# A change to a kernel

A Trainium2 kernel in raw Bass. Each change is traced through the code before it is run; then its result is given, and at the end why.

## The inputs

From the reference program:

~~~python
D_MODEL = 1024
BATCH = 1
SEQ = 2048
DEPTH = 1
HEAD_DIM = 64
FOX_HEADS = 8
FOX_WIDTH = FOX_HEADS * HEAD_DIM
DIFF_HEADS = 4
DIFF_V_DIM = 2 * HEAD_DIM
DIFF_WIDTH = DIFF_HEADS * DIFF_V_DIM
DIFF_QK_WIDTH = DIFF_HEADS * 2 * HEAD_DIM
MIX_WIDTH = FOX_WIDTH + DIFF_WIDTH
D_FF = 4 * D_MODEL
Q_BLOCK = 128
RMS_EPS = 1e-6
FORGET_BIAS_INIT = 3.0
LAMBDA_INIT_STD = 0.1
IN_SPLITS = (FOX_WIDTH, FOX_WIDTH, FOX_WIDTH, FOX_HEADS, DIFF_QK_WIDTH, DIFF_QK_WIDTH, DIFF_WIDTH)
IN_COLS = sum(IN_SPLITS)
kernel_name = "hybrid_fox_diffattn_block"
_drawn_inputs = setup_inputs
def setup_inputs(seed: int = 0) -> dict:
    key = jax.random.key(seed)
    ks = jax.random.split(key, 16)
    f32 = jnp.float32
    def gain(k, n):
        return 1.0 + 0.02 * jax.random.normal(k, (DEPTH, n), f32)
    return {
        "x": jax.random.normal(ks[0], (BATCH, SEQ, D_MODEL), f32),
        "g_pre_mix": gain(ks[1], D_MODEL),
        "w_in": jax.random.normal(ks[2], (DEPTH, D_MODEL, IN_COLS), f32) * D_MODEL ** -0.5,
        "b_forget": FORGET_BIAS_INIT + 0.1 * jax.random.normal(ks[3], (DEPTH, FOX_HEADS), f32),
        "lambda_q1": LAMBDA_INIT_STD * jax.random.normal(ks[4], (DEPTH, HEAD_DIM), f32),
        "lambda_k1": LAMBDA_INIT_STD * jax.random.normal(ks[5], (DEPTH, HEAD_DIM), f32),
        "lambda_q2": LAMBDA_INIT_STD * jax.random.normal(ks[6], (DEPTH, HEAD_DIM), f32),
        "lambda_k2": LAMBDA_INIT_STD * jax.random.normal(ks[7], (DEPTH, HEAD_DIM), f32),
        "g_subln": gain(ks[8], DIFF_V_DIM),
        "w_out": jax.random.normal(ks[9], (DEPTH, MIX_WIDTH, D_MODEL), f32) * MIX_WIDTH ** -0.5,
        "g_post_mix": gain(ks[10], D_MODEL),
        "g_pre_mlp": gain(ks[11], D_MODEL),
        "w_up": jax.random.normal(ks[12], (DEPTH, D_MODEL, D_FF), f32) * D_MODEL ** -0.5,
        "w_down": jax.random.normal(ks[13], (DEPTH, D_FF, D_MODEL), f32) * D_FF ** -0.5,
        "g_post_mlp": gain(ks[14], D_MODEL),
    }
def setup_inputs(seed=0):
    import zlib
    import numpy as np
    out = dict(_drawn_inputs(seed))
    spreads = {}
    factors = {'b_forget': 23.312,
     'g_subln': 3.849,
     'g_post_mix': 10.567,
     'g_pre_mlp': 37.481,
     'g_post_mlp': 60.904}
    for name, (base, spread) in spreads.items():
        noise = np.random.default_rng([zlib.crc32(name.encode()), seed]).standard_normal(out[name].shape)
        drawn = base * np.exp(spread * noise) if base else spread * noise
        out[name] = __import__('jax').numpy.asarray(drawn.astype(out[name].dtype))
    for name, factor in factors.items():
        out[name] = (out[name] * factor).astype(out[name].dtype)
    return out
~~~

## The kernel

This version passes the check below. Parts that the changes do not touch are left out, as marked.

~~~python
from collections import defaultdict, namedtuple
from contextlib import ExitStack
import concourse.bass as bass
from concourse import mybir
F32 = mybir.dt.float32
F32R = mybir.dt.float32r
ALU = mybir.AluOpType
ACT = mybir.ActivationFunctionType
AX = mybir.AxisListType
P = 128
D = 1024
S = 2048
KT = D // P
# ... lines 14 to 21 left out
FOX, DIFF = 0, 1
# ... lines 23 to 29 left out
    def sb(self, name, shape, dt=F32):
        return self.ctx.enter_context(self.nc.sbuf_tensor(f"{self.stage}_{name}", shape, dt))
    def ps(self, name, shape):
        return self.ctx.enter_context(self.nc.psum_tensor(f"{self.stage}_{name}", shape, F32))
    def sem(self, name):
        return self.ctx.enter_context(self.nc.semaphore(f"{self.stage}_{name}"))
# ... lines 36 to 48 left out
    for m, (what, n, rb) in enumerate(names):
# ... lines 50 to 55 left out
    last = {}
    for m, job in enumerate(jobs):
        last[job.what, job.n] = m
# ... lines 59 to 78 left out
def project(nc, x, g_pre_mix, w_in, b_forget, qk, vals, q_rows, k_rows):
# ... lines 80 to 83 left out
    OR = 4
# ... lines 85 to 91 left out
    before = {}
    on_bank = {}
    for m, job in enumerate(jobs):
        before[m] = on_bank.get(job.bank)
# ... lines 96 to 104 left out
        for n, part in enumerate(parts):
# ... lines 106 to 109 left out
    with ExitStack() as ctx:
        r = Room(nc, ctx, "pj")
        ident = r.sb("ident", [P, P])
# ... lines 113 to 170 left out
        def pair(t):
# ... lines 172 to 185 left out
        def split_to(z):
# ... lines 187 to 189 left out
            cols = slice(n * P, (n + 1) * P)
            return v_hi[:, :, cols], v_lo[:, :, cols]
        @block.sync
        def _(sp):
# ... lines 194 to 204 left out
            sp.dma_start(gain[:, :], g_pre_mix[0:1, :].to_broadcast([P, D])).then_inc(gain_loaded, 16)
# ... lines 206 to 227 left out
        def _(pool):
            def scale_row(t):
# ... lines 230 to 232 left out
                pool.tensor_tensor(rstd[:, t:t + 1], ms[:, t:t + 1], power[:, :], ALU.pow).then_inc(rstd_step, 1)
            def split_lo(z):
                hi, lo = split_to(z)
                pool.wait_ge(w_hi_ready, z + 1)
                pool.tensor_tensor(lo, raw[:, z % 2], f32(hi), ALU.subtract).then_inc(w_ready, 1)
            def segments(rows, h0, h1, k):
                return rows[k, h0:h1, :].rearrange("h (s j) -> (h s) j", j=SEG)
            pool.memset(ident[:, :], 0.0).then_inc(const_ready, 1)
# ... lines 241 to 278 left out
            for rows, k, src in ((q_rows, 1, zeros), (q_rows, 2, ones), (q_rows, 3, zeros),
                                 (k_rows, 0, negs), (k_rows, 1, zeros), (k_rows, 3, zeros)):
                pool.dma_start(segments(rows, H, H + D4, k), src[0:D4 * SEGS, :]).then_inc(rows_stored, 16)
            for rows, k, src in ((q_rows, 2, negs), (q_rows, 3, negs), (k_rows, 0, ones), (k_rows, 1, ones)):
                pool.dma_start(segments(rows, 0, H, k), src[:, :]).then_inc(rows_stored, 16)
            for piece in range(2, len(pieces)):
                if pieces[piece][0] == "val0" and pieces[piece][1] == 0:
                    for k, src, step in ((0, c_hi, GATES - 1), (1, c_lo, GATES)):
                        pool.wait_ge(gate_step, step)
                        pool.dma_start(segments(q_rows, 0, H, k), f32(src[:, :])).then_inc(rows_stored, 16)
                        pool.dma_start(segments(k_rows, 0, H, k + 2), f32(src[:, :])).then_inc(rows_stored, 16)
                split_lo(piece)
        @block.scalar
        def _(act):
# ... lines 293 to 299 left out
            def split_hi(z):
# ... lines 301 to 306 left out
                elif what == "val1":
                    act.wait_ge(multiplied, last_job["val", FOX] + 1)
                hi, _ = split_to(z)
                act.activation(hi, raw[:, z % 2], ACT.Copy).then_inc(w_hi_ready, 1)
            def store(job):
                act.wait_ge(evacuated, jobs.index(job) + 1)
                src = f32(out_sb[:, job.out % OR, :])
                if job.what == "logit":
                    act.dma_start(logits[:, :, job.rb * 512:(job.rb + 1) * 512].rearrange("z h n -> (z h) n"),
                                  src[0:2 * H, 0:512]).then_inc(stored[job.out % OR], 16)
                elif job.what == "qk":
                    act.dma_start(qk[job.n, :, :, job.rb * 512:(job.rb + 1) * 512].rearrange("z p n -> p z n"),
                                  src.rearrange("p (z n) -> p z n", z=2)).then_inc(stored[job.out % OR], 16)
                else:
                    act.dma_start(vals[job.n, :, job.rb * P:(job.rb + 1) * P, :].rearrange("i p c -> p i c"),
                                  src.rearrange("p (i c) -> p i c", c=256)).then_inc(stored[job.out % OR], 16)
# ... lines 323 to 327 left out
            for what, m, lo, hi in sequence:
                if what == "flip":
                    act.wait_ge(flipped, m + 1)
                    act.activation(h_hi[:, :, bass.ts(m, P)], pair(m), ACT.Copy).then_inc(h_hi_ready, 1)
# ... lines 332 to 359 left out
        def _(dve):
            def normalise(t):
# ... lines 362 to 364 left out
                dve.scalar_tensor_tensor(out=xn[:, t % 2, :], in0=xin[:, t % XR, :], scalar=rstd[:, t:t + 1],
                                         in1=gain[:, :], op0=ALU.mult, op1=ALU.mult).then_inc(xn_ready, 1)
# ... lines 367 to 427 left out
        def _(pe):
            pe.wait_ge(const_ready, 4)
            for what, m, lo, hi in sequence:
# ... lines 431 to 473 left out
                if hi == KT:
                    last.then_inc(multiplied, 1)
PROB_COLUMNS = 141 * 128
PRING = 4
# ... lines 478 to 484 stand in the diff
Turn = namedtuple("Turn", "n b j off end")
def attention_blocks():
    blocks, qb = [], 0
    for u in range(8):
        kind, i = u % 2, u // 2
        order = (0, 1, 2, 3) if kind == FOX else (1, 3, 2, 0)
        for J in order:
# ... lines 492 to 495 left out
def attention_scores(blocks):
    scores = []
    for b in blocks:
        for a in (3, 2, 1, 0):
            keys = (4 * b.J + a + 1) * P
            parts = 2 if keys > 1024 else 1
            for s in ((b.s,) if b.kind == FOX else (0, 1)):
                for part in range(parts):
                    lo = 1024 * part
# ... lines 505 to 515 left out
    places, former, owner, at = {}, {}, [None] * (PROB_COLUMNS // P), 0
# ... lines 517 to 526 left out
class Walk:
    def __init__(self):
        self.steps, self.number, self.lines = [], {}, {}
    def step(self, what, arg, engine, holds, urgency, after=(), result=None, line=None):
        n = len(self.steps)
        self.number[what, arg] = n
        line = (engine, line or what)
        after = [self.number[a] for a in after if a is not None]
        self.steps.append((what, arg, engine, holds, holds if result is None else result, urgency, after,
                           self.lines.get(line)))
        self.lines[line] = n
    def order(self):
        count = len(self.steps)
        missing, followers, heirs = [0] * count, defaultdict(list), {}
        for n, (_, _, _, _, _, _, after, ahead) in enumerate(self.steps):
# ... lines 542 to 555 left out
        while events:
# ... lines 557 to 560 left out
            for engine, waiting in able.items():
# ... lines 562 to 564 left out
                waiting.remove(n)
                what, arg, _, holds, result, _, _, _ = self.steps[n]
                begun.append((what, arg))
                free[engine] = now + holds
                events.setdefault(now + holds, [])
                events.setdefault(now + result + 0.05, []).append(n)
                if n in heirs:
                    lift(heirs[n])
# ... lines 573 to 581 stand in the diff
    walk = Walk()
    by_block, turns_of, parts_of = defaultdict(list), defaultdict(list), defaultdict(list)
    last_score, last_pv, last_q, q_blocks = {}, {}, {}, {}
    for b in blocks:
        q_blocks.setdefault(b.qb, b)
    for sc in scores:
        by_block[sc.b].append(sc)
        parts_of[sc.b, sc.a, sc.s].append(sc)
        last_q[blocks[sc.b].qb] = sc
        for p in pieces_of(sc):
            last_score[blocks[sc.b].u, p] = sc
    for t in turns:
        turns_of[t.b].append(t)
# ... lines 595 to 601 stand in the diff
            loaded.add((what, arg))
            walk.step(what, arg, "SP", holds, urgency, after, holds + 4, line=(what, arg))
    def load_piece(what, u, p, urgency):
        held = u - (2 if p < 2 else 1)
        user, last = ("score", last_score) if what == "load_k" else ("pv", last_pv)
        load(what, (u, p), urgency, [(user, last[held, p])] if held >= 0 else ())
    def variance(b, urgency):
        before = diffs.index(b) - 1
        walk.step("var", b, "PE", 0.25, urgency, [("o_sq", b), ring[-TRING]], 0.45, line="ring")
        walk.step("o_var", b, "DVE", 0.2, urgency,
# ... lines 612 to 626 stand in the diff
        for k, sc in enumerate(ahead):
            at = b.n - 1 + SPREAD * k / len(ahead) - LEAD - (EARLY if not fox and b.J == 3 else 0)
            parts, two, keys = parts_of[b.n, sc.a, sc.s], sc.parts == 2, sc.lo + sc.width
            for p in pieces_of(sc):
                load_piece("load_k", b.u, p, b.n - 2)
            walk.step("score", sc, "PE", 0.00089 * sc.width + 0.03, at + RUSH["score"],
# ... lines 633 to 646 left out
                after.append(("mix", tiles[-3]) if len(tiles) > 2 else None)
            walk.step("exp", sc, "ACT", 0.49 + 0.00083 * sc.width, at + RUSH["exp"], after)
            if sc.part and (fox or sc.s == 0):
                walk.step("fix", (b.n, sc.a), "POOL", 2.0, at + RUSH["fix"], [("corr", sc), ("exp", parts[0])])
            if not fox and sc.s == 1 and sc.part == sc.parts - 1:
                walk.step("chain", (b.n, sc.a), "DVE", 0.9 if two else 0.36, at + RUSH["chain"],
                          [("exp", sc), ("corr", sc) if two else None])
# ... lines 654 to 669 stand in the diff
                after = [("exp", sc) for sc in ahead] + [("fix", (b.n, a)) for a in range(4) if low]
            else:
                after = [("mix", (b.n, a)) for a in range(4)]
            after.append(ring[-TRING] if len(ring) >= TRING else None)
            ring.append(("lo", t))
            load_piece("load_v", b.u, t.j // 4, b.n - 1)
            walk.step("turn", t, "PE", 0.0012 * width, at + RUSH["turn"], after, 0.0012 * width + 0.17, line="ring")
            walk.step("hi", t, "ACT", 0.2 + 0.00083 * width, at + RUSH["hi"],
                      [("turn", t), ("pv", turns[t.n - PRING]) if t.n >= PRING else None])
            walk.step("lo", t, "DVE", 0.16 + 0.00104 * width, at + RUSH["lo"], [("hi", t)], line="ring")
            cost = (0.0009 if fox else 0.00135) * width
# ... lines 681 to 688 stand in the diff
        else:
            d = diffs.index(b)
# ... lines 691 to 700 stand in the diff
    scores = attention_scores(blocks)
    turns = attention_turns(blocks)
# ... lines 703 to 715 stand in the diff
    last_score = {sc.b: sc for sc in scores}
    top_no = {sc.g: n for n, sc in enumerate(sc for sc in scores if sc.part == 1)}
    fix_no = {at: n + 1 for n, at in enumerate((sc.b, sc.a) for sc in scores
                                              if sc.part == 1 and (blocks[sc.b].kind == FOX or sc.s == 0))}
    tile_no, chain_done, mix_done = {}, {}, {}
    chains, mixes = 0, {True: 0, False: 0}
    for sc in scores:
# ... lines 723 to 737 left out
    with ExitStack() as ctx:
# ... lines 739 to 742 left out
        q2 = r.sb("q2", [P, 2, 2, 512], F32R)
        v_sb = r.sb("v_sb", [P, 6, 4, 256], F32R)
        probs = r.sb("probs", [P, PROB_COLUMNS])
        probs1 = r.sb("probs1", [P, 2, S])
# ... lines 747 to 753 stand in the diff
        ident = f32(ident_r[:, :])
        mask_q = r.sb("mask_q", [P, P], F32R)
        mean = r.sb("mean", [P, 1])
        half_power = r.sb("half_power", [P, 4])
        inverse = r.sb("inverse", [P, 4])
        nmax = r.sb("nmax", [P, SETS, 4, 2, 2])
        rsum = r.sb("rsum", [P, SETS, 4, 2, 2])
        top = r.sb("top", [P, SETS, 4, 2])
# ... lines 762 to 768 stand in the diff
        nlam = r.sb("nlam", [P, 1])
        gsub = r.sb("gsub", [P, 1])
        made = o_sq[:, 0:2 * P].rearrange("p (a n) -> p a n", n=P)
        lam_in = o_sq[:, 2 * P:4 * P].rearrange("p (a d) -> p a d", d=HD)
        ps_s = r.ps("ps_s", [P, 2, 1024])
        ps_t = r.ps("ps_t", [P, TRING, 512])
# ... lines 775 to 786 left out
        exped = r.sem("exped")
        fixed = r.sem("fixed")
        chained = r.sem("chained")
        mixed = r.sem("mixed")
# ... lines 791 to 805 stand in the diff
        block = ctx.enter_context(nc.Block())
        def tile(sc):
            at = places[sc.b, sc.a] + sc.lo
            return probs[:, at:at + sc.width]
# ... lines 810 to 816 left out
        def _(sp):
            for what, arg in steps:
                if what == "load_k":
                    u, p = arg
                    kind, i, n = u % 2, u // 2, k_slot(u, p)
                    held = u - (2 if p < 2 else 1)
                    if held >= 0:
                        sp.wait_ge(scored, max(sc.g for sc in scores if blocks[sc.b].u == held
# ... lines 825 to 827 left out
                    cols = slice(512 * p, 512 * p + 512)
                    src = qk[(4 if kind == FOX else 12) + i, :, :, cols].rearrange("z (s r) n -> z r s n", s=2)
                    sp.dma_start(f32(k1[0:64, n]), src[0]).then_inc(k_loaded[n], 16)
                    sp.dma_start(f32(k1[64:P, n]), src[0]).then_inc(k_loaded[n], 16)
                    sp.dma_start(f32(k2[64:P, n]), src[1]).then_inc(k_loaded[n], 16)
                    if kind == FOX:
                        sp.dma_start(f32(k2[0:4, n]), k_rows[:, 2 * i:2 * i + 2, cols]).then_inc(k_loaded[n], 16)
# ... lines 835 to 838 left out
                elif what == "load_q":
                    b, n = arg, arg.qb % 2
                    if b.qb >= 2:
                        sp.wait_ge(scored, max(sc.g for sc in scores if blocks[sc.b].qb == b.qb - 2) + 1)
                    else:
                        sp.wait_ge(const_pool, 1)
                    cols = slice(512 * b.J, 512 * b.J + 512)
                    src = qk[(0 if b.kind == FOX else 8) + b.i, :, :, cols].rearrange("z (s r) n -> z r s n", s=2)
                    sp.dma_start(f32(q1[0:64, n]), src[0]).then_inc(q_loaded[n], 16)
                    sp.dma_start(f32(q1[64:P, n]), src[1]).then_inc(q_loaded[n], 16)
                    sp.dma_start(f32(q2[64:P, n]), src[0]).then_inc(q_loaded[n], 16)
# ... lines 850 to 856 left out
                elif what == "load_v":
                    u, p = arg
                    held = u - (2 if p < 2 else 1)
                    if held >= 0:
                        sp.wait_ge(p_used, max(t.n for t in turns if blocks[t.b].u == held and t.j // 4 == p) + 1)
# ... lines 862 to 891 stand in the diff
                sp.wait_ge(o_stored[s], 16 * ((len(pairs) + ORING - 1 - s) // ORING))
        @block.gpsimd
        def _(pool):
            pool.memset(f32(q2[0:64, :, :, :]), 0.0).then_inc(const_pool, 1)
# ... lines 896 to 898 left out
            pool.memset(half_power[:, :], -0.5).then_inc(const_pool, 1)
            pool.memset(inverse[:, :], -1.0).then_inc(const_pool, 1)
# ... lines 901 to 906 left out
            def row_link(ins):
                steps_done[0] += 1
                ins.then_inc(row_step, 1)
                pool.wait_ge(row_step, steps_done[0])
            for what, arg in steps:
                if what == "fix":
                    n, a = arg
                    low = probs[:, places[n, a]:places[n, a] + 1024]
                    first, second = (sc for sc in scores if (sc.b, sc.a) == arg and side(sc) == 0)
                    pool.wait_ge(corrected, top_no[second.g] + 1)
                    pool.wait_ge(exped, first.g + 1)
                    pool.tensor_tensor(low, low, corr[:, n % SETS, a, 0:1].to_broadcast([P, 1024]), ALU.mult)\
                        .then_inc(fixed, 1)
                elif what == "mix" and arg[1] not in DVE_TILES:
# ... lines 921 to 925 left out
                    if keys > 1024:
# ... lines 927 to 929 left out
                        pool.tensor_tensor(one[:, 0:1024], one[:, 0:1024],
                                           factor[:, par, a, 1:2].to_broadcast([P, 1024]), ALU.mult).then_inc(mixed, 1)
# ... lines 932 to 938 left out
                    else:
                        pool.tensor_tensor(one[:, 0:keys], one[:, 0:keys],
                                           factor[:, par, a, 0:1].to_broadcast([P, keys]), ALU.mult).then_inc(mixed, 1)
                        pool.wait_ge(mixed, base - 1)
                        pool.tensor_tensor(probs[:, at:at + keys], probs[:, at:at + keys], one[:, 0:keys],
                                           ALU.add).then_inc(mixed, 1)
# ... lines 945 to 954 stand in the diff
                                                        corr[:, par, :, 0], ALU.mult))
                            row_link(pool.tensor_tensor(total[:, par, :, 0], total[:, par, :, 0],
                                                        rsum[:, par, :, 0, 1], ALU.add))
# ... lines 958 to 983 stand in the diff
                act.wait_ge(const_pool, 3)
                act.dma_start(lam_in[:, n, :], v[0:1, :].to_broadcast([P, HD])).then_inc(const_loaded, 16)
            act.dma_start(gsub[:, :], g_subln.rearrange("o d -> d o")).then_inc(const_loaded, 16)
# ... lines 987 to 989 left out
            for what, arg in steps:
                if what == "corr":
                    sc, par, s = arg, arg.b % SETS, side(arg)
                    act.wait_ge(topped, top_no[sc.g] + 1)
                    act.activation(corr[:, par, sc.a, s:s + 1], nmax[:, par, sc.a, s, 0:1], ACT.Exp, scale=-1.0,
                                   bias=top[:, par, sc.a, s:s + 1]).then_inc(corrected, 1)
# ... lines 996 to 1002 stand in the diff
                        act.wait_ge(maxed, sc.g + 1)
                        bias = nmax[:, par, sc.a, s, 0:1]
                    else:
# ... lines 1006 to 1010 left out
                    act.activation(out, ps_s[:, sc.g % 2, 0:sc.width], ACT.Exp, bias=bias,
                                   accum_out=rsum[:, par, sc.a, s, sc.part:sc.part + 1]).then_inc(exped, 1)
                elif what == "hi":
                    t, at = arg, ring_at["turn", arg]
                    act.wait_ge(x_ready, at + 1)
# ... lines 1016 to 1019 left out
                elif what == "o_half":
                    f = fox_no[arg.n]
                    act.wait_ge(p_used, last_turn[arg.n].n + 1)
                    if arg.n:
                        act.wait_ge(o_free, arg.n)
                    act.activation(o_half[:, :], ps_o[64:P, :], ACT.Copy).then_inc(o_half_ready, 1)
                elif what == "o_sq":
                    d = diff_no[arg.n]
                    act.wait_ge(p_used, last_turn[arg.n].n + 1)
                    if d:
                        act.wait_ge(x_ready, ring_at["var", diffs[d - 1]] + 1)
                    act.activation(o_sq[:, :], ps_o[:, :], ACT.Square).then_inc(o_squared, 1)
        @block.vector
        def _(dve):
# ... lines 1034 to 1046 left out
            dve.tensor_scalar(gsub[:, :], gsub[:, :], 1.0 - LAM_INIT, None, ALU.mult).then_inc(const_dve, 1)
# ... lines 1048 to 1054 left out
            for what, arg in steps:
# ... lines 1056 to 1064 left out
                elif what == "lo":
                    t, at = arg, ring_at["turn", arg]
                    dve.wait_ge(hi_ready, t.n + 1)
                    dve.tensor_tensor(p_lo[:, t.n % PRING, t.off:512], ps_t[:, at % TRING, t.off:512],
                                      f32(p_hi[:, t.n % PRING, t.off:512]), ALU.subtract).then_inc(x_free, 1)
                elif what == "chain":
# ... lines 1071 to 1073 left out
                    sums = rsum[:, par, a, :, 0]
                    if last.parts == 2:
                        dve.wait_ge(corrected, top_no[last.g] + 1)
                        sums = total[:, par, a, :]
# ... lines 1078 to 1088 left out
                elif what == "mix" and arg[1] in DVE_TILES:
# ... lines 1090 to 1093 left out
                    if keys > 1024:
                        dve.scalar_tensor_tensor(out=probs[:, at + 1024:at + keys], in0=one[:, 1024:keys],
                                                 scalar=factor[:, par, a, 0:1], in1=probs[:, at + 1024:at + keys],
                                                 op0=ALU.mult, op1=ALU.add).then_inc(mixed_dve, 1)
# ... lines 1098 to 1103 left out
                elif what == "o_add":
                    n, q = arg.n, arg.qb
                    if q >= ORING:
                        dve.wait_ge(o_stored[q % ORING], 16 * (q // ORING))
                    if arg.kind == FOX:
                        dve.wait_ge(o_half_ready, fox_no[n] + 1)
                        dve.tensor_tensor(o_sb[64 * arg.s:64 * arg.s + 64, q % ORING, :], ps_o[0:64, :], o_half[:, :],
                                          ALU.add).then_inc(o_free, 1)
                    else:
# ... lines 1113 to 1122 stand in the diff
                                             in1=ps_t[:, at % TRING, 0:4], op0=ALU.mult, op1=ALU.add).then_inc(x_free, 1)
        @block.tensor
        def _(pe):
            pe.wait_ge(const_dve, 2)
            seen = set()
# ... lines 1128 to 1131 left out
            for what, arg in steps:
# ... lines 1133 to 1157 left out
                elif what == "turn":
# ... lines 1159 to 1168 left out
                    if at >= TRING:
                        pe.wait_ge(x_free, at - TRING + 1)
# ... lines 1171 to 1173 left out
                    last.then_inc(x_ready, 1)
                elif what == "pv":
                    t, b = arg, blocks[arg.b]
                    p, ring = t.j // 4, t.n % PRING
# ... lines 1178 to 1180 left out
                    if start and b.n >= 1:
                        pe.wait_ge(o_free, b.n)
                    pe.wait_ge(x_free, ring_at["turn", t] + 1)
# ... lines 1184 to 1194 left out
                elif what == "var":
                    at = ring_at["var", arg]
                    pe.wait_ge(o_squared, diff_no[arg.n] + 1)
                    pe.wait_ge(x_free, at - TRING + 1)
# ... lines 1199 to 1204 stand in the diff
        r = Room(nc, ctx, "mo")
        w_hi = r.sb("w_hi", [P, KT, D], F32R)
        w_lo = r.sb("w_lo", [P, KT, D], F32R)
        m_raw = r.sb("m_raw", [P, 2, KT, P])
# ... lines 1209 to 1217 left out
        ident = r.sb("ident", [P, P])
# ... lines 1219 to 1250 left out
        def _(sp):
# ... lines 1252 to 1254 left out
            sp.dma_start(g_post[:, :], g_post_mix[0:1, :].to_broadcast([P, D])).then_inc(gains_loaded, 16)
            sp.dma_start(g_pre[:, :], g_pre_mlp[0:1, :].to_broadcast([P, D])).then_inc(gains_loaded, 16)
# ... lines 1257 to 1268 left out
        def _(pool):
            pool.memset(ident[:, :], 0.0).then_inc(const_ready, 1)
# ... lines 1271 to 1276 left out
            with pool.Fori(0, RT) as t:
                for n in range(2):
# ... lines 1279 to 1282 left out
                    pool.tensor_tensor(rstd[:, n, bass.ds(t, 1)], ss[:, n, bass.ds(t, 1)], power[:, :],
                                       ALU.pow).then_inc(rstd_step, 1)
# ... lines 1285 to 1328 left out
        def _(dve):
# ... lines 1330 to 1338 left out
            def norms(i, s, t):
                dve.wait_ge(rstd_step, 4 * t + 2)
                dve.wait_ge(x2_stored[s], 16 * (i + 1))
                dve.scalar_tensor_tensor(out=y[:, s, :], in0=acc[:, s, :], scalar=rstd[:, 0, bass.ds(t, 1)],
                                         in1=g_post[:, :], op0=ALU.mult, op1=ALU.mult).then_inc(y_step, 1)
# ... lines 1344 to 1346 left out
            def pre_norm(i, s, t):
                dve.wait_ge(rstd_step, 4 * t + 4)
                dve.scalar_tensor_tensor(out=xn[:, s, :], in0=y[:, s, :], scalar=rstd[:, 1, bass.ds(t, 1)],
                                         in1=g_pre[:, :], op0=ALU.mult, op1=ALU.mult).then_inc(xn_ready, 1)
# ... lines 1351 to 1379 left out
        def _(pe):
            pe.sem_inc(multiplied, 2)
            def multiply_first():
                pe.wait_ge(m_ready, 3)
                for k in range(KT):
                    pe.wait_ge(w_ready, k + 1)
                    for lhs, rhs in ((m_hi, w_hi), (m_hi, w_lo), (m_lo, w_hi)):
                        for b in range(D // 512):
                            cols = slice(b * 512, (b + 1) * 512)
# ... lines 1389 to 1392 left out
            def multiply(i, s, t):
# ... lines 1394 to 1396 left out
                for b in range(D // 512):
                    cols = slice(b * 512, (b + 1) * 512)
# ... lines 1399 to 1404 left out
            def transpose(s, t):
                pe.wait_ge(xn_ready, t + 3)
                pe.wait_ge(h_ready, t + 1)
                for k in range(KT):
                    last = pe.transpose(flip[:, s, k * P:(k + 1) * P], xn[:, s, k * P:(k + 1) * P], ident[:, :])
                last.then_inc(flipped, 1)
# ... lines 1411 to 1420 left out
def mlp(nc, h_hi, h_lo, h2T, w_up, w_down, x2, g_post_mlp, out):
# ... lines 1422 to 1430 left out
    with ExitStack() as ctx:
# ... lines 1432 to 1491 left out
        def row(n):
            return ((1 - n // ST) * ST + n % ST) * P
        def first(c):
# ... lines 1495 to 1500 left out
        def _(sp):
# ... lines 1502 to 1512 left out
            def load_x(n):
                if n >= XS:
                    sp.wait_ge(stored[n % XS], 16 * (n // XS))
                sp.dma_start(xres[:, n % XS, :], x2[row(n):row(n) + P, :]).then_inc(x_loaded[n % XS], 16)
# ... lines 1517 to 1548 left out
        def _(pool):
# ... lines 1550 to 1552 left out
            def lo_up(n):
                for f in range(FT):
                    cols = slice(f * P, (f + 1) * P)
# ... lines 1556 to 1558 left out
            def lo_down(n):
                for half in range(2):
                    cols = slice(half * 512, (half + 1) * 512)
# ... lines 1562 to 1606 left out
        def _(act):
            act.sem_inc(relued, 4)
            def hi_up(n, f, early=False):
                cols = slice(f * P, (f + 1) * P)
# ... lines 1611 to 1616 left out
            def hi_down(n, early):
                act.wait_ge(dn_loaded, 16 * (n + 1))
                for half in range(2):
                    cols = slice(half * 512, (half + 1) * 512)
# ... lines 1621 to 1655 left out
        def _(dve):
# ... lines 1657 to 1679 left out
            def down(w, c, s):
# ... lines 1681 to 1684 left out
                for b, (t, half) in enumerate(by_tile if final(c) else by_half):
                    g = n * YB + b
                    cols = slice(half * 512, (half + 1) * 512)
# ... lines 1688 to 1705 left out
        def _(pe):
            pe.sem_inc(up_done, UB)
            pe.sem_inc(dn_done, 2 * YB)
            def up(w, c, s):
                n = w * NC + c
                for b in range(UB):
# ... lines 1712 to 1714 left out
                    cols = slice(f * P, (f + 1) * P)
# ... lines 1716 to 1728 left out
            def down(w, c, s):
# ... lines 1730 to 1732 left out
                for b, (t, half) in enumerate(by_tile if final(c) else by_half):
                    g = n * YB + b
                    cols = slice(half * 512, (half + 1) * 512)
# ... lines 1736 to 1750 left out
def hybrid_block(nc, x, g_pre_mix, w_in, b_forget, lambda_q1, lambda_k1, lambda_q2, lambda_k2,
                 g_subln, w_out, g_post_mix, g_pre_mlp, w_up, w_down, g_post_mlp, out):
    qk = nc.dram_tensor("qk", [16, 2, P, S], F32).ap()
# ... lines 1754 to 1769 left out
def kernel(**inputs):
# ... lines 1771 to 1776 left out
    for name in _INS:
        a = _np.ascontiguousarray(inputs[name])
        arrays[f"in_{name}_dram"] = a
        args.append(nc.dram_tensor(f"in_{name}_dram", a.shape, _mybir.dt.from_np(a.dtype), kind="ExternalInput").ap())
    args.append(nc.dram_tensor("out_0_dram", (1, S, D), _mybir.dt.float32, kind="ExternalOutput").ap())
# ... lines 1782 to 1784 left out
~~~

## The check

Each version is built for the chip and then run in the instruction-level simulator with its race detector on. The run must end, and the outputs must be finite and agree with the reference within bounds. A version can fail by a data race, a semaphore race, a deadlock, NaN or inf, wrong values, a read of memory that it has not written, or a refusal by the build. The simulator fills memory that was never written with NaN and refuses most reads of bytes that still belong to an earlier tile.

## Change 1, to the kernel above

~~~diff
--- before.py
+++ after.py
@@ -478,7 +478,7 @@
 TRING = 3
 SETS = 6
 ORING = 3
-VAR_LAG = 5
+SPREAD_LAG, VAR_LAG, POW_LAG = 2, 3, 5
 DVE_TILES = (0,)
 Block = namedtuple("Block", "n kind i J s u qb")
 Score = namedtuple("Score", "g b a s part parts lo width last")
@@ -573,9 +573,9 @@
         assert len(begun) == count, (len(begun), count)
         self.ends = now
         return begun
-RUSH = {"score": -1.22, "max": -0.39, "corr": 0.1, "exp": 0.11, "fix": 0.34, "chain": -0.49, "mix": 0.53,
-        "turn": 0.12, "hi": 0.1, "lo": -0.23, "pv": 0.25}
-SPREAD, LEAD, EARLY = 1.06, 0.49, 0.72
+RUSH = {"score": -1.22, "max": -0.7, "corr": 0.23, "exp": 0.25, "fix": -0.06, "chain": 0.11, "mix": 0.53,
+        "turn": 0.12, "hi": 0.07, "lo": -0.12, "pv": 0.25}
+SPREAD, LEAD, EARLY = 1.23, 0.49, 0.0
 def pieces_of(sc):
     return range(sc.lo // 512, (sc.lo + sc.width + 511) // 512)
 def attention_steps(blocks, scores, turns):
@@ -595,7 +595,8 @@
         last_pv[blocks[t.b].u, t.j // 4] = t
     diffs = [b for b in blocks if b.kind == DIFF]
     _, former = probability_columns(blocks)
-    ring, tiles, loaded = [], [], set()
+    ring, tiles, loaded, due = [], [], set(), []
+    pairs = [[b for b in blocks if b.qb == q] for q in range(blocks[-1].qb + 1)]
     def load(what, arg, urgency, after=()):
         holds = 0.6 if what == "load_v" else 2.6
         if (what, arg) not in loaded:
@@ -612,15 +613,26 @@
                   [("var", b), ("rows", b), ("o_pow", diffs[before]) if before >= 0 else None], line="ring")
         ring.append(("o_var", b))
         walk.step("o_pow", b, "POOL", 1.1, urgency,
-                  [("o_var", b), ("row_out", blocks[b.n - 4]) if b.n >= 4 else None])
-        walk.step("row_out", b, "SP", 0.6, urgency, [("o_pow", b)], 10.0, line=("row_out", b.n % 4))
-        finish([b], urgency)
-    def finish(pair, urgency):
-        q = pair[0].qb
-        walk.step("row_in", q, "SP", 0.6, urgency,
-                  [("row_out", b) for b in pair] + [("o_scale", q - 2) if q >= 2 else None], 6.0, line=("row_in", q % 2))
-        walk.step("o_scale", q, "POOL", 1.3, urgency, [("row_in", q)] + [("o_add", b) for b in pair])
+                  [("o_var", b), ("spread", b.qb - 2) if b.qb >= 2 else None])
+    def finish(q, urgency):
+        pair = pairs[q]
+        walk.step("spread", q, "PE", 0.5, urgency,
+                  [("rows" if b.kind == FOX else "o_pow", b) for b in pair] + [ring[-TRING]],
+                  0.7, line="ring")
+        walk.step("o_scale", q, "DVE", 0.7, urgency, [("spread", q)] + [("o_add", b) for b in pair], line="ring")
+        ring.append(("o_scale", q))
         walk.step("store", q, "SP", 0.6, urgency, [("o_scale", q)], 6.0, line=("store", q % ORING))
+    def advance(urgency, all_of_them=False):
+        for item in list(due):
+            item[2] -= 1
+            if item[2] > 0 and not all_of_them:
+                continue
+            due.remove(item)
+            if item[0] == "var":
+                variance(item[1], urgency)
+                due.append(["spread", item[1].qb, POW_LAG])
+            else:
+                finish(item[1], urgency)
     for b in blocks:
         ahead, mine, fox = by_block[b.n], turns_of[b.n], b.kind == FOX
         load("load_q", q_blocks[b.qb], b.n - 2, [("score", last_q[b.qb - 2])] if b.qb >= 2 else ())
@@ -654,16 +666,10 @@
                 walk.step("mix", (b.n, sc.a), *(("DVE", 0.3 + 0.0016 * keys) if sc.a in DVE_TILES else
                                                 ("POOL", (0.8 if two else 0.4) + 0.0043 * keys)), at + RUSH["mix"],
                           [("chain", (b.n, sc.a)), ("fix", (b.n, sc.a)) if two else None])
-        held = blocks[b.n - 4] if b.n >= 4 else None
-        if fox:
-            walk.step("rows", b, "POOL", 1.5, b.n - 1 + SPREAD,
-                      [("exp", ahead[-1]), ("corr", ahead[-1]) if ahead[-1].part else None,
-                       ("row_out", held) if held else None])
-            walk.step("row_out", b, "SP", 0.6, b.n, [("rows", b)], 10.0, line=("row_out", b.n % 4))
-        else:
+        if not fox:
             d = diffs.index(b)
             walk.step("rows", b, "POOL", 0.25, b.n - 1 + SPREAD,
-                      [("chain", (b.n, 0)), ("o_var", diffs[d - 4]) if d >= 4 else None])
+                      [("chain", (b.n, 0)), ("o_var", diffs[d - 4]) if d >= 4 else None], line="squares")
         for k, t in enumerate(mine):
             at, width, low = b.n + k / len(mine), 512 - t.off, t.j < 8 and b.J >= 2
             if fox:
@@ -681,8 +687,11 @@
             walk.step("pv", t, "PE", cost, at + 2 / len(mine) + RUSH["pv"],
                       [("lo", t), ("load_v", (b.u, t.j // 4)), ("o_add", blocks[b.n - 1]) if k == 0 and b.n else None],
                       cost + 0.2)
-            if b.n and blocks[b.n - 1].kind == DIFF and k == min(VAR_LAG, len(mine) - 1):
-                variance(blocks[b.n - 1], at)
+            advance(at)
+        if fox:
+            walk.step("rows", b, "POOL", 2.0, b.n + 0.3,
+                      [("exp", ahead[-1]), ("corr", ahead[-1]) if ahead[-1].part else None,
+                       ("spread", b.qb - 2) if b.qb >= 2 else None])
         end = b.n + 1 + 2 / len(mine)
         if fox:
             walk.step("o_half", b, "ACT", 0.6, end, [("pv", mine[-1])])
@@ -691,10 +700,13 @@
             walk.step("o_sq", b, "ACT", 0.6, end, [("pv", mine[-1]), ("var", diffs[d - 1]) if d else None])
         walk.step("o_add", b, "DVE", 0.69, end, [("o_half" if fox else "o_sq", b),
                                                 ("store", b.qb - ORING) if b.qb >= ORING else None])
-        if fox and b.s == 1:
-            finish([blocks[b.n - 1], b], end)
+        if not fox:
+            due.append(["var", b, VAR_LAG])
+        elif b.s == 1:
+            due.append(["spread", b.qb, SPREAD_LAG])
         if b is blocks[-1]:
-            variance(b, end)
+            while due:
+                advance(end, True)
     return walk.order()
 def attend(nc, qk, vals, q_rows, k_rows, lams, g_subln, mixT):
     blocks = attention_blocks()
@@ -703,13 +715,12 @@
     steps = attention_steps(blocks, scores, turns)
     places, former = probability_columns(blocks)
     pairs = [[b for b in blocks if b.qb == q] for q in range(blocks[-1].qb + 1)]
-    col_rows = nc.dram_tensor("col_rows", [KT, 2, S], F32).ap()
     fox_no = {b.n: n for n, b in enumerate(b for b in blocks if b.kind == FOX)}
     diffs = [b for b in blocks if b.kind == DIFF]
     diff_no = {b.n: n for n, b in enumerate(diffs)}
     ring_at, ring = {}, 0
     for what, arg in steps:
-        if what in ("turn", "var"):
+        if what in ("turn", "var", "spread"):
             ring_at[what, arg] = ring
             ring += 1
     last_turn = {t.b: t for t in turns}
@@ -747,7 +758,6 @@
         p_hi = r.sb("p_hi", [P, PRING, 512], F32R)
         p_lo = r.sb("p_lo", [P, PRING, 512], F32R)
         o_sb = r.sb("o_sb", [P, ORING, 512])
-        recips = r.sb("recips", [P, 2, 512])
         o_half = r.sb("o_half", [64, 512])
         o_sq = r.sb("o_sq", [P, 512])
         ident_r = r.sb("ident_r", [P, P], F32R)
@@ -762,7 +772,8 @@
         corr = r.sb("corr", [P, SETS, 4, 2])
         total = r.sb("total", [P, SETS, 4, 2])
         factor = r.sb("factor", [P, SETS, 4, 2])
-        row = r.sb("row", [P, 4, 4])
+        row = r.sb("row", [P, 2, 4])
+        wide = r.sb("wide", [P, 2, 4, 2, 64])
         squares = r.sb("squares", [P, 4, 4])
         var = r.sb("var", [P, 4])
         lam_s = r.sb("lam_s", [P, 4])
@@ -791,15 +802,13 @@
         mixed_dve = r.sem("mixed_dve")
         row_step = r.sem("row_step")
         summed = r.sem("summed")
-        row_out = [r.sem(f"row_out{n}") for n in range(4)]
+        squared = r.sem("squared")
         x_ready = r.sem("x_ready")
         x_free = r.sem("x_free")
         hi_ready = r.sem("hi_ready")
         p_used = r.sem("p_used")
         o_half_ready = r.sem("o_half_ready")
-        row_in = [r.sem(f"row_in{n}") for n in range(2)]
         o_free = r.sem("o_free")
-        o_scaled = r.sem("o_scaled")
         o_squared = r.sem("o_squared")
         o_pow = r.sem("o_pow")
         o_stored = [r.sem(f"o_stored{s}") for s in range(ORING)]
@@ -862,30 +871,9 @@
                     sp.dma_start(f32(v_sb[:, k_slot(u, p)]),
                                  vals[u % 2, u // 2, 512 * p:512 * p + 512, :].rearrange("(t k) c -> k t c", k=P))\
                       .then_inc(v_loaded[k_slot(u, p)], 16)
-                elif what == "row_out":
-                    n = arg.n
-                    if arg.kind == FOX:
-                        sp.wait_ge(summed, n + 1)
-                    else:
-                        sp.wait_ge(o_pow, diff_no[n] + 1)
-                    to = col_rows[arg.i if arg.kind == FOX else 4 + arg.i, arg.s, 512 * arg.J:512 * arg.J + 512]
-                    sp.dma_start(to.rearrange("(a q) -> q a", q=P), row[:, n % 4, :], allow_slow_non_contiguous=True)\
-                      .then_inc(row_out[n % 4], 16)
-                elif what == "row_in":
-                    q, first = arg, pairs[arg][0]
-                    cols = slice(512 * first.J, 512 * first.J + 512)
-                    for b in pairs[q]:
-                        sp.wait_ge(row_out[b.n % 4], 16 * (b.n // 4 + 1))
-                    if q >= 2:
-                        sp.wait_ge(o_scaled, q - 1)
-                    if first.kind == FOX:
-                        src = col_rows[first.i, :, cols].unsqueeze(1).to_broadcast([2, 64, 512])
-                    else:
-                        src = col_rows[4 + first.i, 0:1, cols].to_broadcast([P, 512])
-                    sp.dma_start(recips[:, q % 2, :], src).then_inc(row_in[q % 2], 16)
                 elif what == "store":
                     q, first = arg, pairs[arg][0]
-                    sp.wait_ge(o_scaled, q + 1)
+                    sp.wait_ge(x_free, ring_at["spread", q] + 1)
                     sp.dma_start(mixT[first.i + (0 if first.kind == FOX else 4), :, 512 * first.J:512 * first.J + 512],
                                  o_sb[:, q % ORING, :]).then_inc(o_stored[q % ORING], 16)
             for s in range(ORING):
@@ -945,10 +933,9 @@
                 elif what == "rows":
                     b, par = arg, arg.n % SETS
                     if b.kind == FOX:
-                        out = row[:, b.n % 4, :]
                         pool.wait_ge(exped, last_score[b.n].g + 1)
-                        if b.n >= 4:
-                            pool.wait_ge(row_out[b.n % 4], 16 * (b.n // 4))
+                        if b.qb >= 2:
+                            pool.wait_ge(x_ready, ring_at["spread", b.qb - 2] + 1)
                         if last_score[b.n].parts == 2:
                             pool.wait_ge(corrected, top_no[last_score[b.n].g] + 1)
                             row_link(pool.tensor_tensor(total[:, par, :, 0], rsum[:, par, :, 0, 0],
@@ -958,26 +945,22 @@
                             sums = total[:, par, :, 0]
                         else:
                             sums = rsum[:, par, :, 0, 0]
-                        pool.tensor_tensor(out, sums, inverse[:, :], ALU.pow).then_inc(summed, 1)
+                        row_link(pool.tensor_tensor(row[:, b.qb % 2, :], sums, inverse[:, :], ALU.pow))
+                        pool.tensor_copy(wide[:, b.qb % 2, :, b.s, :],
+                                         row[:, b.qb % 2, :].unsqueeze(2).to_broadcast([P, 4, 64])).then_inc(summed, 1)
                     else:
                         d = diff_no[b.n]
                         sums = total[:, par, :, 0] if last_score[b.n].parts == 2 else rsum[:, par, :, 0, 0]
                         pool.wait_ge(chained, chain_done[b.n, 0])
                         if d >= 4:
                             pool.wait_ge(x_free, ring_at["var", diffs[d - 4]] + 1)
-                        pool.tensor_tensor(squares[:, d % 4, :], sums, sums, ALU.mult).then_inc(summed, 1)
-                elif what == "o_scale":
-                    q = arg
-                    pool.wait_ge(row_in[q % 2], 16 * (q // 2 + 1))
-                    pool.wait_ge(o_free, pairs[q][-1].n + 1)
-                    pool.tensor_tensor(o_sb[:, q % ORING, :], o_sb[:, q % ORING, :], recips[:, q % 2, :], ALU.mult)\
-                        .then_inc(o_scaled, 1)
+                        pool.tensor_tensor(squares[:, d % 4, :], sums, sums, ALU.mult).then_inc(squared, 1)
                 elif what == "o_pow":
-                    n = arg.n
+                    q = arg.qb
                     pool.wait_ge(x_free, ring_at["var", arg] + 1)
-                    if n >= 4:
-                        pool.wait_ge(row_out[n % 4], 16 * (n // 4))
-                    pool.tensor_tensor(row[:, n % 4, :], var[:, :], half_power[:, :], ALU.pow).then_inc(o_pow, 1)
+                    if q >= 2:
+                        pool.wait_ge(x_ready, ring_at["spread", q - 2] + 1)
+                    pool.tensor_tensor(row[:, q % 2, :], var[:, :], half_power[:, :], ALU.pow).then_inc(o_pow, 1)
         @block.scalar
         def _(act):
             for n, v in enumerate(lams):
@@ -996,7 +979,10 @@
                 elif what == "exp":
                     sc, par, s = arg, arg.b % SETS, side(arg)
                     if sc.a == 3 and sc.part == 0 and s == 0 and sc.b >= SETS:
-                        act.wait_ge(summed, sc.b - SETS + 1)
+                        if blocks[sc.b - SETS].kind == FOX:
+                            act.wait_ge(summed, fox_no[sc.b - SETS] + 1)
+                        else:
+                            act.wait_ge(squared, diff_no[sc.b - SETS] + 1)
                     if sc.part == 0 and s == 0 and former[sc.b, sc.a] is not None:
                         act.wait_ge(x_ready, ring_at["turn", last_turn[former[sc.b, sc.a]]] + 1)
                     if sc.part == 0:
@@ -1113,10 +1099,16 @@
                         dve.wait_ge(o_squared, diff_no[n] + 1)
                         dve.tensor_scalar(o_sb[:, q % ORING, :], ps_o[:, :], gsub[:, :], None, ALU.mult)\
                            .then_inc(o_free, 1)
+                elif what == "o_scale":
+                    q, at = arg, ring_at["spread", arg]
+                    dve.wait_ge(x_ready, at + 1)
+                    dve.wait_ge(o_free, pairs[q][-1].n + 1)
+                    dve.tensor_tensor(o_sb[:, q % ORING, :], ps_t[:, at % TRING, :], o_sb[:, q % ORING, :], ALU.mult)\
+                       .then_inc(x_free, 1)
                 elif what == "o_var":
                     at, d = ring_at["var", arg], diff_no[arg.n]
                     dve.wait_ge(x_ready, at + 1)
-                    dve.wait_ge(summed, arg.n + 1)
+                    dve.wait_ge(squared, d + 1)
                     if d:
                         dve.wait_ge(o_pow, d)
                     dve.scalar_tensor_tensor(out=var[:, :], in0=squares[:, d % 4, :], scalar=EPS,
@@ -1199,6 +1191,20 @@
                     for a in range(4):
                         last = pe.matmul(ps_t[:, at % TRING, a:a + 1], o_sq[:, a * P:(a + 1) * P], mean[:, :],
                                          start=True, stop=True)
+                    last.then_inc(x_ready, 1)
+                elif what == "spread":
+                    q, at, first = arg, ring_at["spread", arg], pairs[arg][0]
+                    if first.kind == FOX:
+                        pe.wait_ge(summed, fox_no[pairs[q][1].n] + 1)
+                    else:
+                        pe.wait_ge(o_pow, diff_no[first.n] + 1)
+                    pe.wait_ge(x_free, at - TRING + 1)
+                    for a in range(4):
+                        if first.kind == FOX:
+                            factors = wide[:, q % 2, a].rearrange("p s r -> p (s r)")
+                        else:
+                            factors = row[:, q % 2, a:a + 1].to_broadcast([P, P])
+                        last = pe.transpose(ps_t[:, at % TRING, a * P:(a + 1) * P], factors, ident)
                     last.then_inc(x_ready, 1)
 def mix_out(nc, mixT, w_out, x, g_post_mix, g_pre_mlp, x2, h2T, rows_hi, rows_lo):
     with ExitStack() as ctx:
~~~

### Trace

1. Hunks in order.
- Constants: `SPREAD_LAG, VAR_LAG, POW_LAG = 2, 3, 5`; the `RUSH` and `SPREAD` weights change, so engine orders change.
- `attention_steps`: `row_out` and `row_in` go; `spread` (PE) and `o_scale` (now DVE, line "ring") come in; a `due` list delays them. DIFF `rows` get line "squares", and FOX `rows` are created after the turns.
- `attend`: `col_rows` goes; "spread" joins `ring_at`. `recips` goes, `row` becomes [P,2,4], `wide` [P,2,4,2,64] is new.
- Semaphores: `row_out`, `row_in`, `o_scaled` go; `squared` comes.
- SP: `store` waits on `x_free`. Pool: FOX rows write `row`, then `wide`; DIFF rows increment `squared`; `o_pow` writes `row[:, q % 2]`. ACT: the SETS guard is split. DVE: `o_scale` is new. PE: `spread` makes four transposes into a `ps_t` slot.

2. Creation order: does every `after` name exist, given that `self.number[a]` would raise otherwise? J has 4(J+1) turns. A FOX pair's spread comes on turn 2 of the next block. DIFF: var on turn 3 of the next block, spread 5 turns later. Items appended during `advance` are not visited in that call, since it loops over `list(due)`.
- Tightest boundary: q=6 is J=2, q=7 is J=0 (4 turns). var(6) is created on turn 3 of q=7; spread(6) on turn 8, the fourth turn of q=8, s=0. FOX `rows` of that block is created after the loop and asks for spread(6): present.
- var(7) is on turn 3 of q=8, s=0; its `o_pow` asks for spread(5), created on turn 8 of q=6's 12 turns. spread(7) is on turn 4 of q=8, s=1; q=9's rows want it: present.
- `o_add` of q=8 wants store(5), and q=9 wants store(6): present. `o_sq` of the next DIFF wants the last var, always made on turn 3 of at least 4.
- End: `due` holds spread(30), then var(31). The first `advance(end, True)` makes both, and o_pow(31) asks for spread(29); the second makes spread(31). The list empties.

3. Ring counts. PE issues turn, var and spread on one line; DVE issues lo, o_var and o_scale on one line, in matching creation order. `ring.append(("o_scale", q))` keeps the list aligned, so `ring[-TRING]` at a spread's creation is entry at-3, which is what `pe.wait_ge(x_free, at - TRING + 1)` asks. For at=10 the wait is 8: entries 0..7 released, entry 7 having used slot 1, the slot of 10. Each of x_ready (PE only) and x_free (DVE only) has a single incrementing engine. Counts are unambiguous.

4. Deadlock? Spread waits `summed` for the pair's second block or `o_pow`; both are modelled. o_scale waits x_ready and `o_free`, with both o_adds modelled. FOX rows and o_pow wait spread(q-2), modelled. Store waits for o_scale, modelled. The walk emits steps only as these finish, and same-line counters follow creation order. No added wait exceeds its modelled edge.

5. Splitting `summed`. Pool may now swap FOX rows and DIFF rows, since their lines differ. FOX copies count 1,2,... against `fox_no + 1`; DIFF squares count against `diff_no + 1`. The ACT guard for b=6 looks at block 0, FOX, waiting summed 1. o_var waits `squared, d + 1`. Each counter is ordered by its own line.

6. `row` and `wide` reuse. q=2 writes slot 0 after x_ready for spread(0). q=8 FOX writes after spread(6), itself after o_pow(6). `wide` was last read by an earlier spread, and the Trainium skill's tensor page says matmuls complete in program order, so the later x_ready covers it. The copy reads `row` after `row_link` has waited on the pow: read-after-write closed.

7. Within a pair, s=1's pow overwrites `row[:, q % 2]` that s=0's `tensor_copy` read. Is that unordered? Both run on Pool, and for one-part blocks no wait lies between that certainly covers the copy. The two accesses touch the same partitions, so the same Q7 core handles both. The Trainium skill's GPSIMD page has a core start instruction N+1 after finishing its own share of N, and its hazard concerns partitions another core wrote. Here no value crosses cores and the order is read, then write. It closes for the hardware; it remains the least explicit ordering in the diff.

8. `spread` operands. `wide[:, q % 2, a]` is [P,2,64] with strides 64 and 1, so it merges to [P,128]. `row[...,a:a+1].to_broadcast([P, P])` has free step 0 and keeps dim 0 as the partition. Input and identity are fp32 and the output is fp32, 128 columns each, 512 in all: one bank. out[j, a*128+p] = factors[p, j]; for FOX, j = 64s + r picks head s, matching `o_sb[64 * arg.s:...]`. The column order equals the old "(a q) -> q a" store. Values agree.

9. `o_scale` on DVE: in0 is PSUM, in1 SBUF, a single PSUM tensor, fp32, out in place over the same elements. o_sb was written by DVE o_add, and the wait `o_free >= pairs[q][-1].n + 1` closes that read-after-write. For FOX q=0 the count is 2, both halves. The three ps_t slots are separate banks, so PE in a neighbouring slot does not collide.

10. Store waits `x_free, ring_at["spread", q] + 1`, the completion of o_scale. o_add at q+3 waits `o_stored`. The removed waits on `row_out` and `row_in` guarded `col_rows`, `recips` and the old `row` slots, whose old readers are gone.

11. `var`: o_pow reads it after x_free of var; the next o_var waits `o_pow, d`. `squares` d%4 waits the x_free of var d-4. `o_sq` is overwritten after x_ready of var d-1. All hold.

12. Space: wide is 4096 B per partition, recips was 4096, row shrinks from 64 to 32. Copy shapes: destination [P,4,64], source [P,4,1] broadcast to [P,4,64]: equal and fully written before `summed`.

13. Later rows and changed weights against set reuse: exp of block b+6 waits for rows of b before rsum is rewritten. Corr of b+6 is a separate ACT line; its model edges are in left-out lines, and its code waits are unchanged, so nothing printed shows a break.

14. Forecast: no certain fault stands. The riskiest new access is the ps_t slot shared by spread and turns, closed by `pe.wait_ge(x_free, at - TRING + 1)` and the common "ring" line. The remaining doubts are step 7's queue-ordered overwrite and the unseen corr edges. A pass is expected.

Verdict before the run: it passes the check (chance of passing: 80 in 100).

### Result

The version failed with a data race.

~~~text
RaceCondition: Single-core race (core 0)
WRITE(at_row) without proper synchronization with prior op READ(at_row) which is Pool instruction #110, but this WRITE is only synchronized with Pool instructions through #109.
Prior Instruction I-4516 :  PL TensorCopy wait:S[at_row_step]>=1 out=[dt.float32@at_wide_set:[[1024, 128], [128, 4], [1, 64]]] in=[dt.float32@at_row_set:[[8, 128], [1, 4], [0, 64]]]  update:S[at_summed]++1
Current Instruction I-4518 :  PL TensorTensor wait:S[at_exped]>=8 out=[dt.float32@at_row_set:[[8, 128], [1, 4]]] in=[dt.float32@at_rsum_set+16:[[96, 128], [4, 4]], dt.float32@at_inverse_set:[[4, 128], [1, 4]]] op=AluOpType.pow  update:S[at_row_step]++1
~~~

## Trying a fix

Step 7 names this overlap but closes it by queue order. Block 0's copy, I-4516 (Pool #110), reads `row`; block 1's pow, I-4518, waits `exped` for 8 and covers only #109. The check wants a counted completion; waiting on `summed` before the second pow supplies it, keeping both buffers unchanged.

~~~diff
--- before.py
+++ after.py
@@ -946,4 +946,6 @@
                         else:
                             sums = rsum[:, par, :, 0, 0]
+                        if b.s == 1:
+                            pool.wait_ge(summed, fox_no[b.n])
                         row_link(pool.tensor_tensor(row[:, b.qb % 2, :], sums, inverse[:, :], ALU.pow))
                         pool.tensor_copy(wide[:, b.qb % 2, :, b.s, :],
~~~

Before block s=1 there are exactly `fox_no[b.n]` FOX copies, each adding one to `summed`, so the wait covers the copy that still reads `row`. Those copies stand earlier in Pool's queue, so no cycle arises. Across pairs, `x_ready` of the spread two pairs back already covers the copies through PE. No space or count changes. The remaining risk is a hidden fault around the reordered `corr` or `exp` steps, whose edges are partly left out. Chance of passing: 85 in 100.

The patched version passed the check.

The run confirms that the race on `row` is gone and that no later fault shows in the check; the patched version was not run on a chip. The patch removes the reported race with a real completion wait. The forecast's doubt about `corr` rested on left-out lines and did not come true.

## Why change 1 failed

The rule behind the message: in the check, a Pool write needs a wait or an explicit drain that covers an earlier Pool read of the same bytes. Before the change, `row[:, b.n % 4, :]` gave the two heads different slots, and a slot was reused only after a wait on `row_out`.

On the chip, both operands cover the same 128 partitions from the same start, so each core overwrites only what it read itself. The Trainium skill's "GPSIMD Engine Reference" starts a core on the next instruction after its own share of the previous one. By that account only the checker objects.

The trace in hindsight. Step 7 went wrong. It named the exact pair, found that "no wait lies between that certainly covers the copy", and then closed it "for the hardware". It assumed that same-core queue order also satisfies the check, which runs a race detector. The printed code pointed the other way: `row_link` makes Pool wait on its own `row_step` after a Pool write, and `mix` has `pool.wait_ge(mixed, base - 1)` between Pool instructions. The new copy increments only `summed`, and no printed Pool line of the failing version waits on it.

Step 6 is right about `row` reuse across pairs (q and q-2); the reuse inside a pair is left to step 7. Step 14 then expected a pass, ranked the `ps_t` slot as riskiest, although `pe.wait_ge(x_free, at - TRING + 1)` orders it, and left step 7 as a mere doubt.

To carry over. When a change makes two Pool passes share one buffer slot, look for a wait before the next write that covers the last reader's completion, either directly, as on `summed`, or through another engine, as `x_ready` does across pairs. Under this race detector, Pool queue order does not stand in for that wait, even on identical partitions.
